# A change to a kernel

A Trainium2 kernel in raw Bass. Each change is traced through the code before it is run; then its result is given, and at the end why.

## The inputs

From the reference program:

~~~python
D_MODEL = 1024
BATCH = 1
SEQ = 256
DEPTH = 2
D_MIX = D_MODEL
HG_WIDTH = D_MIX // 2
HG_HEAD_DIM = 128
HG_HEADS = HG_WIDTH // HG_HEAD_DIM
HG_CHUNK = 64
NSA_WIDTH = D_MIX - HG_WIDTH
NSA_HEAD_DIM = 64
NSA_HEADS = NSA_WIDTH // NSA_HEAD_DIM
NSA_KV_GROUPS = 2
NSA_HPG = NSA_HEADS // NSA_KV_GROUPS
CMP_BLOCK = 32
CMP_STRIDE = 16
CMP_HIDDEN = 128
SLC_BLOCK = 64
SLC_TOPK = 16
SLC_LOCAL = 2
WINDOW = 512
Q_BLOCK = 64
N_BUCKETS = 32
MAX_DISTANCE = 128
D_FF = ((8 * D_MODEL // 3 + 255) // 256) * 256
ALPHA = (2.0 * DEPTH) ** 0.25
BETA = (8.0 * DEPTH) ** -0.25
KV_W = NSA_KV_GROUPS * NSA_HEAD_DIM
SPLIT_SIZES = (HG_WIDTH, HG_WIDTH, HG_WIDTH, HG_WIDTH, NSA_WIDTH, KV_W, KV_W, KV_W, KV_W, KV_W, KV_W, 3 * NSA_HEADS)
D_IN = sum(SPLIT_SIZES)
NEG = -1e30
BIG = 1e9
N_HEADS = 16
HEAD_DIM = 64
A_HEADS = 8
B_HEADS = 8
MOBA_BLOCK = 256
MOBA_TOPK = 3
MOBA_Q_CHUNK = 64
IDX_HEADS = 16
IDX_DIM = 64
DSA_TOPK_MAX = 256
DSA_Q_CHUNK = 128
REL_BUCKETS = 32
D_FF_2 = 2816
def setup_inputs(seed=0):
    out = dict(first_inputs(seed))
    for name, value in second_inputs(seed + 1).items():
        if name != "x":
            out[name + "_2"] = value
    return out
def setup_inputs(seed=0):
    import zlib
    import numpy as np
    out = dict(_drawn_inputs(seed))
    spreads = {}
    factors = {'hg_norm_w': 5.1,
     'cmp_pos_k': 33.812,
     'cmp_pos_v': 7.783,
     'rel_bias': 3.712,
     'idx_k_norm_2': 3.413,
     'ffn_norm_2': 2.725,
     'conv_b_2': 2.748,
     'final_norm_2': 8.002}
    for name, (base, spread) in spreads.items():
        noise = np.random.default_rng([zlib.crc32(name.encode()), seed]).standard_normal(out[name].shape)
        drawn = base * np.exp(spread * noise) if base else spread * noise
        out[name] = jnp.asarray(drawn.astype(out[name].dtype))
    for name, factor in factors.items():
        out[name] = (out[name] * factor).astype(out[name].dtype)
    return out
~~~

## The kernel

This version passes the check below. Parts that the changes do not touch are left out, as marked.

~~~python
from contextlib import ExitStack
import numpy as np
import concourse.bass as bass
from concourse import mybir
ALU = mybir.AluOpType
ACT = mybir.ActivationFunctionType
AX_X = mybir.AxisListType.X
F32 = mybir.dt.float32
F32R = mybir.dt.float32r
U8 = mybir.dt.uint8
P = 128
S = 256
NT = S // P
D = 1024
# ... lines 15 to 18 left out
PIECES = 2 * NT
# ... lines 20 to 29 left out
DH = 64
NC = 15
# ... lines 32 to 37 left out
BUCKETS = 32
BIAS_READS = 6
REV = S + P - 1
CB = 4
CG = (NC + CB - 1) // CB
# ... lines 43 to 48 stand in the diff
def woven(steps):
    out, highs, lows = [], [], []
    for step in steps:
        out.append(step)
        if highs:
            out.append(highs.pop(0))
        if step[0] in ("a", "b", "out") and lows:
            out.append(lows.pop(0))
        name = step[1] if step[0] == "b" else f"out{step[1]}" if step[0] == "out" and step[2:] == (1, 1) else None
        if name is not None:
            out.append(("hi", name, 0))
            highs.append(("hi", name, 1))
            lows += [("lo", name, 0), ("lo", name, 1)]
    return out + highs + lows
def out(r, tt):
# ... lines 64 to 85 stand in the diff
                + [("a", "q0"), ("I", 4), ("b", "q0"), ("I", 5), ("a", "k0"), ("I", 6), ("b", "k0"), ("I", 7)]
                + [("S", 0), ("a", "q1"), ("choose", 0, 4), ("b", "q1"), ("S", 1), ("T", 0)]
                + [("a", "k1"), ("V", 0), ("choose", 0, 4), ("b", "k1"), ("S", 2), ("T", 1)]
                + [("a", "q2"), ("V", 1), ("choose", 1, 4), ("b", "q2"), ("S", 3), ("T", 2)]
                + [("a", "k2"), ("V", 2), ("choose", 1, 4), ("unsel",), ("b", "k2"), ("T", 3)])
    else:
        lead = (halves("q0", "k0")
                + [("S", 0), ("a", "q1"), ("b", "q1"), ("S", 1), ("T", 0)]
                + [("a", "k1"), ("V", 0), ("b", "k1"), ("S", 2), ("T", 1)]
                + [("a", "q2"), ("V", 1), ("b", "q2"), ("S", 3), ("T", 2)]
                + [("a", "k2"), ("V", 2), ("b", "k2"), ("T", 3)])
    return woven([("phase", "tiles")] + lead
                 + [("a", "v2"), ("S", 4), ("V", 3), ("b", "v2"), ("T", 4), ("a", "q3"), ("S", 5), ("V", 4), ("b", "q3")]
                 + [("T", 5), ("a", "k3"), ("V", 5), ("oT", 0), ("b", "k3"), ("a", "v3"), ("S", 6), ("oT", 1), ("b", "v3")]
                 + [("phase", "out")] + out(0, 0) + [("T", 6), ("S", 7)] + out(1, 0) + [("V", 6), ("oT", 2), ("T", 7)]
                 + [("phase", "out1")] + out(0, 1) + [("V", 7)] + out(1, 1) + [("oT", 3)] + out(2, 0))
# ... lines 102 to 108 left out
    for step in plan(l):
# ... lines 110 to 128 left out
def plan_uses(l, closing):
    uses = []
    for step in plan(l):
        kind = step[0]
        if kind == "phase":
            uses.append((None, step[1]))
        elif kind in ("a", "b"):
            if (kind == "b") == closing:
                uses.append(((l, step[1]), "D"))
        elif kind == "hid":
            if step[1:] == ((1, 1) if closing else (0, 0)):
                uses.append(((l, "hid"), "X"))
        elif kind in ("S", "T", "I"):
            uses += [((l, kind, i), kind) for i in pair(step[1])]
        elif kind == "V":
            if step[1] % 2 == 0 and not closing:
                uses.append(((l, "V", step[1] // 2), "V"))
# ... lines 146 to 156 stand in the diff
    "norm": {"N": [0, 1, 2, 3]},
}
def bank_uses(closing=False):
    uses = [(None, "levels"), ((0, "hi0"), "D"), ((0, "hi1"), "D"), (("cmpbias",), "X"), (("biasrow",), "X")]
    for l in range(LAYERS):
        uses += [(None, "levels" if l < 2 else "tiles")] + plan_uses(l, closing) + [(None, "norm")]
        mid, end = norm_after(l)
        uses += behind_norm(mid, [(l, "head", j) for j in range(HEAD)], closing)
        uses += [((l, "up", j), "N") for j in [HEAD] + list(range(HEAD)) + list(range(HEAD + 1, FT))]
        if l < LAYERS - 1:
            uses += behind_norm(4 if end == 3 else end, [(l + 1, name) for name in HEAD_TILES[l + 1]], closing)
    return uses
def bank_slots():
    taken, turn, slots, phase = [0] * 8, {}, {}, None
    for key, kind in bank_uses():
        if key is None:
            phase = kind
            continue
        ring = BANKS[phase][kind]
        at = turn.get(tuple(ring), 0)
        turn[tuple(ring)] = at + 1
        b = ring[at % len(ring)]
# ... lines 179 to 195 stand in the diff
    return first + (second + tiles if closing else tiles + second)
def tail(l, kind):
    last = 3 if kind == "out" else FT // 2 - 1
    return [(l, f"{kind}{j}") for j in range(last - TAIL + 1, last + 1)]
def norm_tail(l, kind):
# ... lines 201 to 203 left out
def turned(key):
    return key is not None and key[1:2] in (("xT",), ("oT",))
def build(nc, a):
    stream = stream_order()
    tile_no = {key: i for i, key in enumerate(stream)}
    full_no = {key: i for i, key in enumerate(k for k, kind in bank_uses(True) if k is not None and kind != "V")}
    slots = bank_slots()
    turned_no = {key: i for i, key in enumerate(k for k, _ in bank_uses() if turned(k))}
    assert len(slots) == len(full_no) + 4 * LAYERS and len(tile_no) == len(stream)
    with ExitStack() as ctx:
        def sb(name, shape, dt=F32):
            return ctx.enter_context(nc.sbuf_tensor(name, shape, dt))
        def sem(name):
            return ctx.enter_context(nc.semaphore(name))
# ... lines 218 to 222 left out
        res = sb("res", [P, NT, D])
# ... lines 224 to 232 left out
        hg_mask = sb("hg_mask", [P, len(HALVES), P], U8)
# ... lines 234 to 252 left out
        gates = sb("gates", [P, NT, 24])
# ... lines 254 to 257 left out
        hid = sb("hid", [P, 30])
# ... lines 259 to 261 left out
        with nc.sbuf_tensor("arena", [P, ARENA], F32) as arena:
# ... lines 263 to 273 left out
            assert used[0] <= ARENA, used
            return arena[:, used[0] - n:used[0]]
        f_t, q_t, k_t, dec0, dec1, lev0, lev1 = [take(D) for _ in range(7)]
        dec, lev = [dec0, dec1], [lev0, lev1]
        b_t = dec1
# ... lines 279 to 285 stand in the diff
        v_sw = take(512).rearrange("p (t c) -> p t c", t=NT)
        s_hg = take(D)
        blk = [res[:, i, 512:512 + CMP_KT * 30].rearrange("p (k g n) -> p k g n", k=CMP_KT, g=2) for i in range(2)]
        o_hg = [dec[0][:, 0:512], dec[0][:, 512:1024]]
        o_sq = [dec[1][:, 0:512], dec[1][:, 512:1024]]
        vc8 = res[:, 0, 512:1024].rearrange("p (h d) -> p h d", d=DH)
        cl = res[:, 1, 512:512 + NT * 8 * NC].rearrange("p (t h n) -> p t h n", t=NT, h=8)
        cpT = res[:, 1, 768:768 + 2 * P].rearrange("p (t c) -> p t c", t=NT)
        used[0] = 0
        take(2 * HSLOTS * S)
        h_full = [take(S) for _ in range(2)]
        gate_a = [take(S) for _ in range(2)]
        cval = [take(S) for _ in range(2)]
        cgate = [take(S) for _ in range(2)]
        used[0] += D
        head_rows = [take(2 * S) for _ in range(HEAD)]
# ... lines 302 to 327 left out
        scratch = nc.dram_tensor("bias_rows", (24, REV), F32, kind="Internal").ap()
# ... lines 329 to 341 left out
        bank_full = sem("bank_full")
# ... lines 343 to 362 left out
        diff_done = sem("diff_done")
        decay_done = sem("decay_done")
        level_done = sem("level_done")
        product_done = sem("product_done")
        picked = sem("picked")
# ... lines 368 to 373 stand in the diff
        exp_done = sem("exp_done")
        pv_done = sem("pv_done")
        acc_full = sem("acc_full")
        acc_drained = sem("acc_drained")
        sum_done = sem("sum_done")
# ... lines 379 to 394 left out
        def bank_of(key):
            return bank[:, slots[key][0], :]
        def wait_full(eng, key):
            eng.wait_ge(bank_full, full_no[key] + 1)
        def wait_drained(eng, key):
            eng.wait_ge(bank_drained[slots[key][0]], slots[key][1] + 1)
        def drained(key):
            return bank_drained[slots[key][0]], 1
        def steps(eng, s):
            n = [0]
            def step(ins):
                n[0] += 1
                ins.then_inc(s, 1)
# ... lines 408 to 436 left out
        def split_high(act, i, h):
# ... lines 438 to 444 left out
            act.activation(w_hi[:, i % PARTS, half_tile(h)], raw[:, i % SLOTS, half_tile(h)],
                           ACT.Copy).then_inc(w_hi_done, 1)
# ... lines 447 to 459 left out
        def turned_high(act, key, part):
            wait_full(act, key)
            act.activation(part, bank_of(key).rearrange("p (i t) -> p i t", i=part.shape[1]),
                           ACT.Copy).then_inc(a_hi_done, 1)
        def turned_low(dve, key, part, high):
            dve.wait_ge(a_hi_done, turned_no[key] + X_PARTS + 1)
            dve.tensor_tensor(part, bank_of(key).rearrange("p (i t) -> p i t", i=part.shape[1]), high.bitcast(F32),
                              ALU.subtract).then_inc(*drained(key))
# ... lines 468 to 474 left out
        def bc_mid(ap, n):
            return ap.unsqueeze(1).to_broadcast([ap.shape[0], n, ap.shape[1]])
# ... lines 477 to 484 left out
        def attn_io(l, i):
            half, h = head_of(l, i)
# ... lines 487 to 498 left out
        NLEV = len(HALVES)
        def level_banks(v):
            return bank[:, 4 + 2 * (v % 2):6 + 2 * (v % 2), :].rearrange("p b c -> p (b c)")
# ... lines 502 to 505 left out
        def _(sp):
# ... lines 507 to 525 left out
            for dst, name in ((one_hot_c, "one_hot_c"), (rel_c, "rel_c"), (one_hot[0:BUCKETS, :], "one_hot"),
# ... lines 527 to 529 left out
                sp.dma_start(dst, a[name]).then_inc(start_in, 16)
            load(SLOTS)
            load(SLOTS + 1)
            for dst, name in ((pos[:, :, :, :], "pos"), (head_blocks[:, :], "head_blocks"), (w2[:, :, :], "w2"),
                              (cmp_on[:, :, :], "cmp_on"), (ident[:, :], "ident"), (gnorm[:, :, :], "gnorm"),
                              (idx_norm[:, :], "idx_norm")):
                sp.dma_start(dst, a[name]).then_inc(consts_in, 16)
# ... lines 537 to 542 left out
            for g in range(BIAS_READS):
                heads = slice(g * 24 // BIAS_READS, (g + 1) * 24 // BIAS_READS)
                src = bass.AP(scratch.tensor, heads.start * REV, [[1, P], [REV, 24 // BIAS_READS], [1, S]])
                sp.dma_start(bias_t[:, heads, :], src).then_inc(bias_in, 16)
# ... lines 547 to 554 left out
            for tt in range(NT):
                sp.wait_ge(normed, 8 * PIECES + piece(tt, 1))
                sp.dma_start(a["out"][:, tt, :], res[:, tt, :]).then_inc(out_sem, 16)
# ... lines 558 to 561 left out
        def _(pe):
# ... lines 563 to 567 left out
            def close_bank(ins):
                ins.then_inc(bank_full, 1)
# ... lines 570 to 637 left out
            def level(l, v):
                half = HALVES[v]
                if l * NLEV + v >= 2:
                    pe.wait_ge(picked, l * NLEV + v - 1)
                if v == 0:
# ... lines 643 to 645 left out
                    wait_drained(pe, (l, "hq1"))
                    lhs, rhs = k_t, q_t
                else:
                    pe.wait_ge(level_done, l * (NLEV - 1) + v)
# ... lines 650 to 659 left out
                mm.then_inc(product_done, 1)
            def compress(l, i, part):
                b = open_bank((l, "hid")) if (i, part) == (0, 0) else bank_of((l, "hid"))
                pe.wait_ge(consts_in, CONSTS)
                wait_drained(pe, (l, "kcvc"))
# ... lines 665 to 671 left out
            def compressed(l):
                b = open_bank((l, "kcv"))
                wait_drained(pe, (l, "hid"))
# ... lines 675 to 677 left out
            def compressed_scores(l, odd):
                wait_drained(pe, (l, "kcv"))
                wait_drained(pe, (l, "nq0"))
                wait_drained(pe, (l, "nq1"))
# ... lines 682 to 696 left out
            def compressed_values(l, tt):
                b = open_bank((l, "co", tt))
                wait_drained(pe, (l, "cT"))
                close_bank(pe.matmul(b[:, :], cpT[:, tt, :], vc8[:, :, :].rearrange("p h d -> p (h d)"),
                                     start=True, stop=True))
            def hgrn_values(l, tt):
                b = open_bank((l, "ho", tt))
                pe.wait_ge(picked, (l + 1) * NLEV)
# ... lines 705 to 731 left out
            def values(l, m):
                wait_drained(pe, (l, value_tile(l, 2 * m)))
                group = (l, "V", m // 2)
                b = open_bank(group) if m % 2 == 0 else bank_of(group)
                for i in pair(m):
                    val = attn_io(l, i)[4]
                    wait_drained(pe, (l, "T", i))
                    pt = pT[:, i % 2, :]
                    o0, o1 = [b[:, tt * S + i % 4 * DH:tt * S + (i % 4 + 1) * DH] for tt in range(NT)]
                    pe.matmul(o0, pt[:, 0:P], val(0), start=True, stop=True)
                    pe.matmul(o1, pt[:, P:2 * P], val(0), start=True, stop=False)
                    pe.matmul(o1, pt[:, 2 * P:3 * P], val(1), start=False, stop=True).then_inc(pv_done, 1)
# ... lines 744 to 753 left out
            def turn_outputs(l, r):
                if l < 2 and r < 2:
                    for tt in range(NT):
                        wait_drained(pe, (l, "ho", tt))
                else:
                    wait_drained(pe, (l, "V", (2 * r - 3) if l < 2 else r))
                    if l < 2:
                        for tt in range(NT):
                            wait_drained(pe, (l, "co", tt))
                b = open_bank((l, "oT", r))
                for i in range(2):
                    for tt in range(NT):
                        if l < 2 and r < 2:
                            src = o_hg[tt][:, r * S + i * P:r * S + (i + 1) * P]
                        elif l < 2:
                            src = res[:, tt, (r - 2) * S + i * P:(r - 2) * S + (i + 1) * P]
                        else:
                            src = res[:, tt, r * S + i * P:r * S + (i + 1) * P]
                        mm = pe.transpose(b[:, i * S + tt * P:i * S + (tt + 1) * P], src, ident[:, :])
                close_bank(mm)
            def add_rows(key, left, tt, hf, first, last):
                w = [part.rearrange("p (k c) -> p k c", k=2) for part in weights(key)]
                for kk in range(2):
                    mm = products(bank[:, 4 + 2 * tt + hf, :],
                                  [part[:, kk, tt * P:(tt + 1) * P] for part in left],
                                  [part[:, kk, hf * 512:(hf + 1) * 512] for part in w],
                                  first and kk == 0, last and kk == 1)
                if last:
                    mm.then_inc(acc_full, 1)
                elif (tt, hf) == (NT - 1, 1):
# ... lines 784 to 789 stand in the diff
                for r, tt, hf in rest(l):
                    add_output(l, r, tt, hf)
                x_transposes(norm_after(l)[0], 0)
            def add_tail(l, lefts, norm):
                keys = tail(l, "down")
                for tt in range(NT):
                    for i, (key, left) in enumerate(zip(keys, lefts)):
# ... lines 797 to 800 left out
                        for hf in range(2):
                            add_rows(key, left, tt, hf, False, i == TAIL - 1)
                if norm == 4:
                    x_transposes(norm, 0)
            def turn_heads(l):
                for j in range(HEAD):
                    b = open_bank((l, "up", j))
                    wait_drained(pe, (l, "head", j))
                    for c in range(2):
                        for tt in range(NT):
                            src = tt * S + c * P
# ... lines 812 to 814 left out
            def feed_forward(l):
                for kind, j in ffn_order():
# ... lines 817 to 823 left out
                    elif j < FT // 2 - TAIL:
# ... lines 825 to 827 left out
                        for tt in range(NT):
                            for hf in range(2):
                                add_rows((l, f"down{j}"), hidden(j), tt, hf, j == 0, False)
                end = norm_after(l)[1]
                add_tail(l, [hidden(j) for j in range(FT // 2 - TAIL, FT // 2)], 4 if end == 3 else end)
            def hidden(j):
                i = 2 * j % HSLOTS
# ... lines 835 to 843 stand in the diff
            first_rows()
            half_of_tile((0, "hi0"), True)
            for name in HEAD_TILES[0][1:]:
                half_of_tile((0, name), False)
                half_of_tile((0, name), True)
            pe.wait_ge(start_in, STARTS)
            b = open_bank(("cmpbias",))
            for tt in range(NT):
                for g in range(CG):
                    at = S - 1 + tt * P - 16 * CB * g - 31
                    c = (tt * CG + g) * CB * 8
                    mm = pe.matmul(b[:, c:c + CB * 8], one_hot_c[:, at:at + P], rel_c[:, :],
# ... lines 856 to 860 left out
            for l in range(LAYERS):
                if l > 0:
                    heads = [(l, name) for name in HEAD_TILES[l]]
                    behind_norm_tiles({1: 1, 2: 4, 3: 6}[l], heads, heads)
                for step in plan(l):
# ... lines 866 to 899 left out
                    elif kind == "gtT":
                        wait_drained(pe, (l, "gt"))
# ... lines 902 to 919 left out
        def _(act):
            step = steps(act, act_step)
            def copy_out(key, dst, src=None, scale=1.0):
                wait_full(act, key)
                act.activation(dst, bank_of(key) if src is None else src, ACT.Copy,
                               scale=scale).then_inc(*drained(key))
            def two(ap):
                return ap.rearrange("p (c t) -> p c t", c=2)
            def level_decay(l, v):
                n = l * (NLEV - 1) + v
                half = HALVES[v]
# ... lines 931 to 933 left out
                act.activation(d[:, :, :half], d[:, :, :half], ACT.Exp, scale=-1.0).then_inc(decay_done, 1)
# ... lines 935 to 966 left out
            def up(l, j):
                key = (l, "up", j)
                wait_full(act, key)
                b = bank_of(key)
                if j >= 2:
                    act.wait_ge(h_done, l * FT + j - 1)
                if l < 2:
                    act.activation(gate_a[j % 2], b[:, 0:S], ACT.Silu).then_inc(act_gate, 1)
                else:
                    m = l - 2
                    act.activation(cval[j % 2], b[:, 0:S], ACT.Identity, scale=conv_col[:, m, j, 2:3],
                                   bias=conv_col[:, m, j, 3:4])
                    act.activation(cgate[j % 2], b[:, S:2 * S], ACT.Identity, scale=conv_col[:, m, FT + j, 2:3],
# ... lines 980 to 985 stand in the diff
                if l == 0:
                    act.wait_ge(lb_ready, 1)
                    act.activation(lb_tmp[:, 1, :], lb_tmp[:, 0, :], ACT.Abs)
                step(act.activation(dec[0], f_t, ACT.Abs))
                if l == 0:
# ... lines 991 to 995 left out
            def tile_out(l, name):
                key, i = (l, name), int(name[-1]) if name[-1].isdigit() else 0
                if name[:2] == "hi":
                    copy_out(key, v_hg[:, :, i * S:(i + 1) * S], two(bank_of(key)))
                elif name[:2] == "hf":
                    copy_out(key, f_t[:, i * 512:(i + 1) * 512])
                elif name == "hq0":
                    copy_out(key, q_t[:, 0:512])
                elif name == "hq1":
                    copy_out(key, q_t[:, 512:1024])
                elif name[:2] == "nq":
                    copy_out(key, nq[:, 2 * i:2 * i + 2, :], two(bank_of(key)), scale=-(DH ** -0.5))
                elif name == "kskw":
                    if l == 0:
                        act.wait_ge(rows_out, 16)
                    wait_full(act, key)
                    for kv, dst in enumerate((ks2, kw2)):
                        for g in range(2):
                            for lo in (0, DH):
                                ins = act.activation(dst[lo:lo + DH, g, :],
# ... lines 1016 to 1023 stand in the diff
                if l == 1:
                    act.wait_ge(gap_done, 1)
                    step(act.activation(dec[0], dec[0], ACT.Abs))
                    step(act.activation(dec[0], dec[0], ACT.Exp, scale=-1.0))
                    act.activation(dec[0], dec[0], ACT.Ln, bias=1.0).then_inc(softplus2_done, 1)
                act.wait_ge(kdiff_done, l + 1)
                act.activation(k_t, k_t, ACT.Exp).then_inc(k_done, 1)
            def qkv_out(l, name):
                key, j = (l, name), int(name[-1])
                src = two(bank_of(key))
                if name[:2] == "qi":
                    copy_out(key, qi[:, 2 * j:2 * j + 2, :], src)
                elif name[0] == "q":
                    copy_out(key, q2[:, 2 * j:2 * j + 2, :], src, scale=-(DH ** -0.5))
                elif name[0] == "k":
                    copy_out(key, k2[:, 2 * j:2 * j + 2, :], src)
                else:
                    copy_out(key, v2[:, :, j * S:(j + 1) * S], src)
            def probs(l, m):
                for i in pair(m):
                    half, h = head_of(l, i)
# ... lines 1045 to 1048 left out
                    act.activation(e[:, S:TRI], e[:, S:TRI], ACT.Exp, scale=-1.0,
                                   bias=mxn[:, half, 0, h:h + 1],
                                   accum_out=esum[:, half, 0, h:h + 1]).then_inc(exp_done, 1)
            def hidden_out(l):
# ... lines 1053 to 1055 left out
                for g in range(2):
                    src = bank_of(key)[:, 32 + g * NC:32 + (g + 1) * NC]
                    ins = act.activation(hid_v[:, 4 * g:4 * g + 4, 0:NC], bc_mid(src, 4), ACT.Gelu_apprx_tanh)
                ins.then_inc(*drained(key))
            def hgrn_squares(l, tt):
# ... lines 1061 to 1064 left out
                for h in range(HG_HEADS):
                    ins = act.activation(o_sq[tt][:, h * P:(h + 1) * P], bank_of(key)[:, h * P:(h + 1) * P],
# ... lines 1067 to 1071 left out
            def index_keys(l):
                key = (l, "kwT")
                wait_full(act, key)
                for tt in range(NT):
                    ins = act.activation(small[:, tt, 0:80], bank_of(key)[:, tt * 80:(tt + 1) * 80], ACT.Copy)
                ins.then_inc(*drained(key))
# ... lines 1078 to 1083 left out
            def index_relu(l, m):
                for i in pair(m):
# ... lines 1086 to 1089 left out
                    act.activation(relu[i % 2], bank_of(key)[:, 0:TRI], ACT.Relu,
                                   scale=DH ** -0.5).then_inc(*drained(key))
            for i in range(X_PARTS):
                act.wait_ge(x_in[i], 16)
                act.activation(a_hi[:, 2 * i:2 * i + 2, :], xT0[:, 2 * i:2 * i + 2, :], ACT.Copy).then_inc(a_hi_done, 1)
# ... lines 1095 to 1101 left out
            for l in range(LAYERS):
# ... lines 1103 to 1105 left out
                for step_ in plan(l):
                    kind = step_[0]
                    if kind == "b":
                        (tile_out if l < 2 else qkv_out)(l, step_[1])
                    elif kind == "hi":
                        split_half_behind(act, (l, step_[1]), split_high, step_[2])
                    elif kind == "gates":
# ... lines 1113 to 1121 stand in the diff
                        probs(l, step_[1])
                    elif kind == "I":
                        index_relu(l, step_[1])
                    elif kind == "oT":
                        turned_high(act, (l, "oT", step_[1]), mixed_part(l, step_[1])[0])
                    elif kind == "hid" and step_[1:] == (1, 1):
                        hidden_out(l)
                    elif kind == "gt":
                        key = (l, "gt")
                        wait_full(act, key)
                        act.activation(gate_rows, bank_of(key)[0:24, 0:S], ACT.Exp, scale=-1.0).then_inc(*drained(key))
                    elif kind == "cs" and step_[1] == 1:
                        act.wait_ge(cmp_logit, l + 1)
                        act.activation(cl[:, :, :, :], cl[:, :, :, :], ACT.Exp, scale=-1.0).then_inc(cmp_exp, 1)
                    elif kind == "ho":
# ... lines 1137 to 1148 left out
        def _(dve):
            step = steps(dve, dve_step)
            def level_product(l, v):
                n = l * (NLEV - 1) + v
                half = HALVES[v]
                dve.wait_ge(decay_done, n)
                if n > 2:
                    dve.wait_ge(product_done, l * NLEV + v - 1 if v > 2 else l * NLEV)
                d, o = blocks(dec[v % 2], half), blocks(lev[v % 2], half)
                dve.tensor_tensor(o[:, :, :half], d[:, :, :half], blocks(k_t, half)[:, :, :half], ALU.mult)
                dve.tensor_tensor(o[:, :, half:], d[:, :, half:], blocks(q_t, half)[:, :, half:],
                                  ALU.mult).then_inc(level_done, 1)
            def pick(l, v):
                dve.wait_ge(product_done, l * NLEV + v + 1)
# ... lines 1163 to 1173 stand in the diff
                    key = (l, "S", i)
                    wait_full(dve, key)
                    if i >= LBUFS:
                        wait_full(dve, (l, "T", i - LBUFS))
                    b, o = bank_of(key), lbuf[:, i % LBUFS, :]
# ... lines 1179 to 1192 left out
                    dve.nop().then_inc(*drained(key))
            def probs_turned(l, m):
                for i in pair(m):
# ... lines 1196 to 1199 left out
                    dve.tensor_copy(pT[:, i % 2, :], bank_of(key)[:, 0:TRI]).then_inc(*drained(key))
            def mix(l, g):
                dve.wait_ge(exp_done, l * HEADS + 4 * g + 4)
                half, h = head_of(l, 4 * g)
# ... lines 1204 to 1209 left out
                if l < 2 and g == 2:
                    for tt in range(NT):
                        wait_drained(dve, (l, "co", tt))
# ... lines 1213 to 1215 left out
                if l < 2 and g > 0:
                    step(dve.tensor_tensor(mixed.rearrange("p t (h d) -> p t h d", h=4), ps, w, ALU.mult))
                    dve.tensor_tensor(res[:, :, c], res[:, :, c], mixed, ALU.add).then_inc(*drained(key))
                elif l < 2:
                    dve.tensor_tensor(res[:, :, c].rearrange("p t (h d) -> p t h d", h=4), ps, w,
                                      ALU.mult).then_inc(*drained(key))
                else:
                    dve.tensor_tensor(res[:, :, g * S:(g + 1) * S].rearrange("p t (h d) -> p t h d", h=4), ps, w,
                                      ALU.mult).then_inc(*drained(key))
# ... lines 1225 to 1229 left out
            def norm(n, tt):
                st = nstat[:, tt, :]
                for hf in range(2):
                    c = half_rows(hf)
                    at = sum_of(n) * PIECES + piece(tt, hf)
                    rows = (res if n < 4 else x)[:, tt, c]
                    if n == 4:
                        dve.wait_ge(normed, normed_by(3, tt, hf))
                    else:
                        dve.wait_ge(acc_full, at)
# ... lines 1240 to 1242 left out
                        if 0 < n < 4:
                            dve.wait_ge(normed, normed_by(n - 1, tt, hf))
# ... lines 1245 to 1247 left out
                        else:
                            dve.tensor_tensor(rows, x[:, tt, c], acc, ALU.add).then_inc(acc_drained, 1)
                        dve.wait_ge(acc_drained, at)
                    ins = dve.bn_stats(st[:, 6 * hf:6 * hf + 6], rows)
# ... lines 1252 to 1300 left out
            def up(l, j):
# ... lines 1302 to 1304 left out
                if l < 2:
                    dve.wait_ge(act_gate, l * FT + j + 1)
                    dve.tensor_tensor(full, gate_a[j % 2], b[:, S:2 * S], ALU.mult).then_inc(*drained(key))
                    wait_drained(dve, key)
                else:
                    m = l - 2
                    dve.wait_ge(conv_in, m * FT + j + 1)
                    for tap in (1, 0):
                        lag = 2 - tap
                        for i, c in enumerate((cval[j % 2], cgate[j % 2])):
                            ins = dve.scalar_tensor_tensor(
# ... lines 1316 to 1319 left out
                    ins.then_inc(conv_done, 1)
                    dve.wait_ge(conv_done, m * FT + j + 1)
                    dve.nop().then_inc(*drained(key))
# ... lines 1323 to 1343 left out
            def start():
# ... lines 1345 to 1350 left out
                for tt in range(NT):
                    src = bank_of(key)[:, tt * CG * CB * 8:tt * CG * CB * 8 + NC * 8].rearrange("p (n h) -> p h n", h=8)
                    ins = dve.tensor_tensor(cmp_bias[:, tt, :, :], src, bc_mid(cmp_off[:, tt, :], 8), ALU.add)
                ins.then_inc(*drained(key))
# ... lines 1355 to 1358 left out
                dve.nop().then_inc(*drained(key))
            def hgrn_logs(l):
# ... lines 1361 to 1366 left out
                dve.tensor_tensor(k_t, b_t, f_t, ALU.subtract).then_inc(kdiff_done, 1)
            def hgrn_sums(l):
# ... lines 1369 to 1374 left out
                for h in range(HG_HEADS):
                    ins = dve.tensor_tensor_scan(f_t[:, h * S:(h + 1) * S], ones[:, 0:1].to_broadcast([P, S]),
                                                 b_t[:, h * S:(h + 1) * S], 0.0, ALU.mult, ALU.add)
                ins.then_inc(cumsum_done, 1)
            def hgrn_start(l, v):
                if v == 1:
                    dve.wait_ge(k_done, l + 1)
                    wait_drained(dve, (l, "hq0"))
                    wait_drained(dve, (l, "hq1"))
# ... lines 1384 to 1390 left out
            def blocks_out(l):
                key = (l, "kcvc")
                wait_full(dve, key)
                for i in range(2):
                    for g in range(2):
                        for par in range(2):
                            at = i * S + par
                            full = bank_of(key)
                            base = full[g * DH:(g + 1) * DH, at:at + 1]
                            src = bass.AP(base.tensor, base.offset,
                                          [list(base.ap[0]), [2, CMP_KT], [16, NC]])
                            lo = par * DH
                            ins = dve.tensor_tensor(blk[i][lo:lo + DH, :, g, :], src,
                                                    bc_last(pos[lo:lo + DH, l, i, :], NC), ALU.add)
                ins.then_inc(*drained(key))
            def compressed_out(l):
# ... lines 1407 to 1409 left out
                dve.tensor_tensor(vc8[:, :, :], bc_mid(bank_of(key)[:, DH:2 * DH], 8),
                                  bc_last(head_blocks[:, :], DH), ALU.mult).then_inc(*drained(key))
            def gates_out(l):
# ... lines 1413 to 1415 left out
                dve.tensor_scalar(gf, bank_of(key)[:, 0:48], 1.0, None, ALU.add).then_inc(*drained(key))
                wait_drained(dve, key)
                step(dve.reciprocal(gf, gf))
            def compressed_logits(l, odd):
                key = (l, "cs", odd)
                wait_full(dve, key)
                src = bank_of(key)[:, 0:P].rearrange("p (t j n) -> p t j n", t=NT, j=4)[:, :, :, 0:NC]
                for tt in range(NT):
                    ins = dve.tensor_tensor(cl[:, tt, odd::2, :], src[:, tt, :, :],
                                            cmp_bias[:, tt, odd::2, :], ALU.add)
                ins.then_inc(*drained(key))
            def compressed_probs(l):
                wait_drained(dve, (l, "cs", 0))
                wait_drained(dve, (l, "cs", 1))
# ... lines 1430 to 1435 left out
                for tt in range(NT):
                    ins = dve.tensor_tensor(cmx[:, 2, 8 * tt:8 * tt + 8], cmx[:, 1, 8 * tt:8 * tt + 8],
# ... lines 1438 to 1440 left out
                for tt in range(NT):
                    ins = dve.tensor_tensor(cp[:, tt, :, 0:NC], cl[:, tt, :, :], bc_mid(cmp_on[:, tt, :], 8),
                                            ALU.mult)
                ins.then_inc(cmp_prob, 1)
            def hgrn_out(l):
# ... lines 1446 to 1448 left out
                for tt in range(NT):
                    key = (l, "ho", tt)
                    for h in range(HG_HEADS):
                        c = slice(h * P, (h + 1) * P)
                        ins = dve.scalar_tensor_tensor(o_hg[tt][:, c], bank_of(key)[:, c],
                                                       stat[:, 8 + 4 * tt + h:9 + 4 * tt + h], g_hg[:, tt, c],
                                                       ALU.mult, ALU.mult)
                    ins.then_inc(*drained(key))
# ... lines 1457 to 1478 left out
            for l in range(LAYERS):
# ... lines 1480 to 1483 left out
                for step_ in plan(l):
                    kind = step_[0]
                    if kind == "b" and l < 2:
                        tile_out(l, step_[1])
                    elif kind == "lo":
                        split_half_behind(dve, (l, step_[1]), split_low, step_[2])
                    elif kind == "logs":
                        hgrn_logs(l)
                    elif kind == "sums":
                        hgrn_sums(l)
# ... lines 1494 to 1500 stand in the diff
                        logits(l, step_[1])
                    elif kind == "T":
                        probs_turned(l, step_[1])
                    elif kind == "V" and step_[1] % 2 == 1:
                        mix(l, step_[1] // 2)
                    elif kind == "I":
                        index_sums(l, step_[1])
                    elif kind == "choose":
                        if step_[1:] == (0, 4):
                            dve.wait_ge(relu_used, 16)
                        choose(step_[1], step_[2])
                    elif kind == "unsel":
                        dve.tensor_scalar(unsel, score, 1.5 * NEG, -NEG, ALU.is_gt, ALU.mult).then_inc(unsel_done, 1)
                    elif kind == "oT":
                        high, low = mixed_part(l, step_[1])
# ... lines 1516 to 1524 left out
                    elif kind == "cT":
                        key = (l, "cT")
                        wait_full(dve, key)
                        dve.tensor_copy(cpT[:, :, :].rearrange("p t c -> p (t c)"),
                                        bank_of(key)[:, 0:2 * P]).then_inc(*drained(key))
                    elif kind == "co":
                        key = (l, "co", step_[1])
                        wait_full(dve, key)
                        rows = res[:, step_[1], :]
                        wait_drained(dve, (l, "V", 1))
                        dve.tensor_tensor(rows[:, 0:S], rows[:, 0:S], bank_of(key)[:, 0:S], ALU.add)
                        dve.tensor_copy(rows[:, S:2 * S], bank_of(key)[:, S:2 * S]).then_inc(*drained(key))
# ... lines 1537 to 1548 left out
        def _(pool):
            step = steps(pool, pool_step)
            pool.memset(s_hg, 0.0).then_inc(zeroed, 1)
# ... lines 1552 to 1563 left out
            for l in range(2):
                pool.wait_ge(cumsum_done, l + 1)
                for v in range(1, NLEV):
                    n = l * (NLEV - 1) + v
                    half = HALVES[v]
                    if v > 2:
                        pool.wait_ge(level_done, n - 2)
                    src = blocks(f_t, half)
                    mid = src[:, :, half - 1:half].to_broadcast([P, D // (2 * half), 2 * half])
                    pool.tensor_tensor(blocks(dec[v % 2], half), src, mid, ALU.subtract).then_inc(diff_done, 1)
                wait_full(pool, (l, "hid"))
# ... lines 1575 to 1582 stand in the diff
                ins.then_inc(g_scaled, 1)
                next_gains(2 * l + 1, a["ln2_g"][l], a["ln2_b"][l])
                if l == 1:
                    pool.dma_start(gain4, a["rms_g"][0].partition_broadcast(P)).then_inc(gain4_in, 16)
                    pool.dma_start(w_idx_in, a["w_idx"]).then_inc(w_idx_loaded, 16)
# ... lines 1588 to 1601 left out
            for h in range(16):
                ins = pool.tensor_tensor(bias_t[:, 8 + h, :], bias_t[:, 8 + h, :],
                                         neglog, ALU.add)
            ins.then_inc(bias_log, 1)
# ... lines 1606 to 1625 left out
    for v, half in enumerate(HALVES):
# ... lines 1627 to 1650 left out
def layout(i):
    cols = {}
    for l in range(2):
        w = i["w_in"][l]
        at = dict(zip(("hq", "hf", "hi", "hg", "nq", "kc", "vc", "ks", "vs", "kw", "vw", "gt"),
# ... lines 1656 to 1724 left out
~~~

## The check

Each version is built for the chip and then run in the instruction-level simulator with its race detector on. The run must end, and the outputs must be finite and agree with the reference within bounds. A version can fail by a data race, a semaphore race, a deadlock, NaN or inf, wrong values, a read of memory that it has not written, or a refusal by the build. The simulator fills memory that was never written with NaN and refuses most reads of bytes that still belong to an earlier tile.

## Change 1, to the kernel above

~~~diff
--- before.py
+++ after.py
@@ -43,6 +43,7 @@
 LBUFS = 4
 HALVES = [0, 128, 64, 32, 16, 8, 4, 2, 1]
 TRI = S + P
+BY_BLOCKS = (128, 64, 32)
 HEAD_TILES = {0: ["hi0", "hi1"], 1: ["hi0", "hi1"], 2: ["v0", "v1"], 3: ["v0", "v1"]}
 def halves(*names):
     return [(half, name) for name in names for half in ("a", "b")]
@@ -64,22 +65,25 @@
     return [("out", r, tt, hf) for hf in range(2)]
 def plan(l):
     if l < 2:
-        levels = ([("level", 0), ("b", "nq0"), ("level", 1), ("a", "kcvc"), ("level", 2), ("b", "kcvc"), ("level", 3)]
-                  if l == 0 else
-                  [("b", "nq0"), ("level", 0), ("a", "kcvc"), ("level", 1), ("b", "kcvc"), ("level", 2), ("level", 3)])
-        return woven(halves("hf0", "hf1") + [("a", "hq0"), ("gates",), ("b", "hq0"), ("logs",), ("a", "hq1"), ("sums",), ("b", "hq1")]
-                     + [("a", "kskw"), ("decay", 1), ("b", "kskw"), ("decay", 2), ("a", "nq0")] + levels
-                     + [("a", "vsvw"), ("hid", 0, 0), ("level", 4), ("b", "vsvw"), ("hid", 0, 1), ("level", 5)]
-                     + [("a", "hg0"), ("hid", 1, 0), ("level", 6), ("b", "hg0"), ("hid", 1, 1), ("level", 7)]
-                     + [("a", "hg1"), ("kcv",), ("level", 8), ("b", "hg1"), ("gt",), ("phase", "heads")]
-                     + [("S", 0), ("gtT",), ("ho", 0), ("ho", 1), ("a", "nq1"), ("S", 1), ("T", 0)]
-                     + [("b", "nq1"), ("V", 0), ("S", 2), ("T", 1), ("ho_out",), ("oT", 0), ("oT", 1), ("V", 1), ("S", 3)]
-                     + [("phase", "out")] + out(0, 0) + [("T", 2), ("cs", 0), ("cs", 1)]
-                     + out(1, 0) + [("V", 2), ("S", 4), ("T", 3), ("cT",), ("S", 5), ("V", 3), ("phase", "out1")]
-                     + out(0, 1) + [("T", 4), ("co", 0), ("co", 1), ("S", 6), ("V", 4)]
-                     + out(1, 1) + [("T", 5), ("oT", 2), ("S", 7), ("V", 5)]
-                     + out(2, 0) + [("T", 6), ("T", 7), ("V", 6), ("V", 7)]
-                     + [("out", 2, 1, 0), ("oT", 3), ("out", 2, 1, 1)])
+        lead = halves("hf0", "hf1") + [("a", "hq0"), ("gates",), ("b", "hq0"), ("logs",), ("a", "hq1")]
+        if l == 0:
+            levels = ([("sums",), ("b", "hq1"), ("a", "kskw"), ("decay", 1), ("b", "kskw"), ("decay", 2)]
+                      + [("a", "nq0"), ("level", 0), ("b", "nq0"), ("level", 1), ("a", "kcvc"), ("level", 2), ("b", "kcvc")]
+                      + [("level", 3), ("a", "hg0"), ("level", 4), ("b", "hg0"), ("level", 5), ("gt",), ("a", "hg1")])
+        else:
+            levels = ([("b", "hq1"), ("sums",), ("a", "kskw"), ("b", "kskw"), ("decay", 1), ("a", "nq0"), ("decay", 2)]
+                      + [("b", "nq0"), ("level", 0), ("a", "kcvc"), ("level", 1), ("b", "kcvc"), ("level", 2)]
+                      + [("a", "hg0"), ("level", 3), ("b", "hg0"), ("level", 4), ("gt",), ("a", "hg1"), ("level", 5)])
+        levels += ([("level", 6), ("hid", 0, 0), ("hid", 0, 1), ("b", "hg1"), ("level", 7), ("a", "vsvw"), ("silu",)]
+                   + [("level", 8), ("hid", 1, 0), ("hid", 1, 1), ("phase", "heads"), ("ho", 0), ("ho", 1)])
+        return woven(lead + levels + [("b", "vsvw"), ("kcv",), ("gtT",), ("S", 0), ("a", "nq1"), ("S", 1), ("ho_out",)]
+                     + [("b", "nq1"), ("T", 0), ("phase", "out"), ("S", 2), ("oT", 0), ("oT", 1), ("out", 0, 0, 0)]
+                     + [("V", 0), ("T", 1), ("out", 0, 0, 1), ("S", 3), ("V", 1), ("out", 1, 0, 0), ("T", 2), ("S", 4)]
+                     + [("phase", "out1"), ("out", 1, 0, 1), ("V", 2), ("cs", 0), ("cs", 1), ("T", 3), ("out", 0, 1, 0)]
+                     + [("S", 5), ("V", 3), ("out", 0, 1, 1), ("T", 4), ("cT",), ("S", 6), ("out", 1, 1, 0), ("V", 4)]
+                     + [("T", 5), ("co", 0), ("co", 1), ("out", 1, 1, 1), ("oT", 2), ("S", 7), ("V", 5), ("T", 6)]
+                     + [("out", 2, 0, 0), ("V", 6), ("T", 7), ("out", 2, 0, 1), ("V", 7), ("out", 2, 1, 0), ("oT", 3)]
+                     + [("out", 2, 1, 1)])
     if l == 2:
         lead = ([("kw",)] + halves("qi0") + [("kwT",)] + halves("qi1") + [("kiT",)]
                 + [("a", "qi2"), ("I", 0), ("b", "qi2"), ("I", 1), ("a", "qi3"), ("I", 2), ("b", "qi3"), ("I", 3)]
@@ -146,11 +150,11 @@
         elif kind in ("kcv", "gt", "gtT", "cT", "kw", "kwT", "kiT"):
             uses.append(((l, kind), "X"))
         elif kind in ("cs", "co", "ho", "oT"):
-            uses.append(((l, kind, step[1]), "O" if kind == "oT" else "X"))
+            uses.append(((l, kind, step[1]), {"oT": "O", "ho": "H"}.get(kind, "X")))
     return uses
 BANKS = {
-    "levels": {"D": [0, 1], "X": [2, 3]},
-    "heads": {"D": [0], "S": [1, 5], "T": [2, 6], "V": [3], "X": [7, 4], "O": [7, 6]},
+    "levels": {"D": [1, 0], "X": [2, 3]},
+    "heads": {"D": [0], "S": [1, 5], "T": [2, 6], "V": [3], "X": [6, 2], "H": [7, 4], "O": [7, 4]},
     "tiles": {"D": [0, 4], "I": [2, 6, 3, 7], "S": [1, 5], "T": [2, 6], "V": [3], "X": [7], "O": [7, 6]},
     "out": {"S": [0, 1, 2, 6, 7], "T": [0, 1, 2, 6, 7], "V": [3], "X": [0, 1, 2, 6, 7], "O": [0, 1, 2, 6, 7]},
     "out1": {"S": [0, 1, 2], "T": [0, 1, 2], "V": [3], "X": [0, 1, 2], "O": [0, 1, 2]},
@@ -179,17 +183,11 @@
         slots[key] = (b, taken[b])
         taken[b] += 1
     return slots
-def upper_keys(l, name):
-    slots, found = bank_slots(), {}
-    for key, kind in plan_uses(l, False):
-        if key is None:
-            if kind == name:
-                break
-            continue
-        b, n = slots[key]
-        if b in {"out": (4, 5), "out1": (6, 7)}[name]:
-            found[b] = key
-    return list(found.values())
+def before_output(l, b):
+    slots = bank_slots()
+    uses = plan_uses(l, False)
+    uses = uses[:uses.index((None, "out" if b < 6 else "out1"))]
+    return [key for key, _ in uses if key is not None and slots[key][0] == b][-1]
 def behind_norm(n, heads, closing):
     first, second = [[((n, "xT", tt, q), "N") for q in range(2)] for tt in range(NT)]
     tiles = [(key, "N") for key in heads]
@@ -279,7 +277,7 @@
         mixed = lev0[:, 0:512].rearrange("p (t c) -> p t c", t=NT)
         s_cross = take(512)
         v_hg = take(D).rearrange("p (t c) -> p t c", t=NT)
-        g_hg = f_t.rearrange("p (t c) -> p t c", t=NT)
+        g_hg = res[:, :, 0:512]
         nq = take(D).rearrange("p (j t) -> p j t", j=4)
         ks2 = take(512).rearrange("p (g t) -> p g t", g=2)
         kw2 = take(512).rearrange("p (g t) -> p g t", g=2)
@@ -368,6 +366,7 @@
         cmp_logit = sem("cmp_logit")
         cmp_exp = sem("cmp_exp")
         cmp_prob = sem("cmp_prob")
+        silu_hg = sem("silu_hg")
         g_scaled = sem("g_scaled")
         hg_rstd = sem("hg_rstd")
         logit_done = sem("logit_done")
@@ -784,6 +783,8 @@
                     mm.then_inc(rows_used, 1)
             def add_output(l, r, tt, hf):
                 wait_drained(pe, (l, "oT", r))
+                if r == 0:
+                    wait_drained(pe, before_output(l, 4 + 2 * tt + hf))
                 add_rows((l, f"out{r}"), mixed_part(l, r), tt, hf,
                          r == 0, r == 3)
             def rest_of_output(l):
@@ -835,9 +836,8 @@
                 return h_hi[:, i:i + 2, :], h_lo[:, i:i + 2, :]
             def phase(l, name):
                 if name in ("out", "out1"):
-                    for key in upper_keys(l, name):
-                        wait_drained(pe, key)
-                elif l < 2:
+                    return
+                if l < 2:
                     pe.wait_ge(picked, (l + 1) * NLEV)
                 if l > 0:
                     pe.wait_ge(acc_drained, 2 * l * PIECES)
@@ -980,6 +980,19 @@
                                    bias=conv_col[:, m, FT + j, 3:4]).then_inc(conv_in, 1)
                     act.wait_ge(conv_done, m * FT + j + 1)
                     act.activation(gate_a[j % 2], cgate[j % 2], ACT.Silu).then_inc(silu_done, 1)
+            def pick_blocks(l, v):
+                half = HALVES[v]
+                act.wait_ge(product_done, l * NLEV + v + 1)
+                act.wait_ge(picked, l * NLEV + v)
+                src = level_banks(v)
+                if half == P:
+                    ins = act.activation(s_cross, src[:, 0:512], ACT.Copy)
+                else:
+                    src, dst = [ap.rearrange("p (n t) -> p n t", t=P) for ap in (src, s_hg)]
+                    for at in range(0, P, 2 * half):
+                        rows, cols = slice(at, at + half), slice(at + half, at + 2 * half)
+                        ins = act.activation(dst[rows, :, cols], src[rows, :, cols], ACT.Copy)
+                ins.then_inc(picked, 1)
             def hgrn_gates(l):
                 wait_drained(act, (l, "hf0"))
                 wait_drained(act, (l, "hf1"))
@@ -1016,8 +1029,7 @@
                                                      bank_of(key)[g * DH:(g + 1) * DH, kv * S:(kv + 1) * S], ACT.Copy)
                     ins.then_inc(*drained(key))
                 elif name[:2] == "hg":
-                    wait_full(act, key)
-                    act.activation(g_hg[:, :, i * S:(i + 1) * S], two(bank_of(key)), ACT.Silu).then_inc(*drained(key))
+                    copy_out(key, g_hg[:, :, i * S:(i + 1) * S], two(bank_of(key)))
                 elif name == "vsvw":
                     copy_out(key, v_sw[:, :, :], two(bank_of(key)))
             def hgrn_keys(l):
@@ -1113,9 +1125,15 @@
                         hgrn_gates(l)
                     elif kind == "sums":
                         hgrn_keys(l)
+                    elif kind == "silu":
+                        for i in range(2):
+                            wait_drained(act, (l, f"hg{i}"))
+                        act.activation(g_hg[:, :, :], g_hg[:, :, :], ACT.Silu).then_inc(silu_hg, 1)
                     elif kind == "decay":
                         level_decay(l, step_[1])
                     elif kind == "level":
+                        if HALVES[step_[1]] in BY_BLOCKS:
+                            pick_blocks(l, step_[1])
                         if 1 <= step_[1] <= NLEV - 3:
                             level_decay(l, step_[1] + 2)
                     elif kind == "S":
@@ -1163,11 +1181,8 @@
                 if v > 0:
                     dve.wait_ge(picked, l * NLEV + v)
                 src = level_banks(v)
-                if HALVES[v] == P:
-                    dve.tensor_copy(s_cross, src[:, 0:512]).then_inc(picked, 1)
-                else:
-                    dve.copy_predicated(s_hg.rearrange("p (n t) -> p n t", t=P), bc_mid(hg_mask[:, v, :], 8),
-                                        src.rearrange("p (n t) -> p n t", t=P)).then_inc(picked, 1)
+                dve.copy_predicated(s_hg.rearrange("p (n t) -> p n t", t=P), bc_mid(hg_mask[:, v, :], 8),
+                                    src.rearrange("p (n t) -> p n t", t=P)).then_inc(picked, 1)
             def logits(l, m):
                 for i in pair(m):
                     half, h, _, _, _, bh, indexed = attn_io(l, i)
@@ -1494,7 +1509,8 @@
                     elif kind == "decay":
                         hgrn_start(l, step_[1])
                     elif kind == "level":
-                        pick(l, step_[1])
+                        if HALVES[step_[1]] not in BY_BLOCKS:
+                            pick(l, step_[1])
                         if 1 <= step_[1] <= NLEV - 3:
                             level_product(l, step_[1] + 2)
                     elif kind == "S":
@@ -1575,8 +1591,7 @@
                 if l > 0:
                     pool.wait_ge(normed, 2 * l * PIECES)
                 load_gains(a["ln1_g"][l], a["ln1_b"][l])
-                for i in range(2):
-                    wait_drained(pool, (l, f"hg{i}"))
+                pool.wait_ge(silu_hg, l + 1)
                 for tt in range(NT):
                     g3 = g_hg[:, tt, :].rearrange("p (h v) -> p h v", h=HG_HEADS)
                     ins = pool.tensor_tensor(g3, g3, bc_mid(gnorm[:, l, :], HG_HEADS), ALU.mult)
~~~

### Trace

1. The hunks in order.
 - BY_BLOCKS = (128, 64, 32) is added.
 - plan(l) for l < 2 is reordered: hg0/hg1 move ahead of vsvw, a "silu" step is new, "heads" and ho come earlier, and out steps are interleaved singly.
 - ho moves to bank kind H. Levels D becomes [1, 0]; heads X is [6, 2], H and O are [7, 4].
 - upper_keys becomes before_output(l, b).
 - g_hg moves from f_t to res[:, :, 0:512].
 - Semaphore silu_hg is new.
 - add_output waits per bank for r == 0, and phase returns early for "out"/"out1".
 - ACT gains pick_blocks for v = 1, 2, 3.
 - hg tiles are copied plain, with one Silu later.
 - ACT dispatch gains silu and pick_blocks.
 - DVE pick keeps only the predicated copy and skips v = 1..3.
 - Pool waits silu_hg.

2. Levels D ring, layer 0: hi0→1, hi1→0, hf0→1, hf1→0, hq0→1, hq1→0, kskw→1, nq0→0, kcvc→1, hg0→0, hg1→1, vsvw→0. Layer 1 starts at an even turn, so hf0→1 again. X: cmpbias 2, biasrow 3, gt 2, hid 3. In heads: ho0→7, ho1→4, kcv→6, gtT→2, S0..S3→1, 5, 1, 5, nq1→0, T0→2, T1→6. Levels themselves use banks 4 to 7 outside the slots. Can ho, kcv or S meet a level read? ("phase", "heads") precedes ho and executes `pe.wait_ge(picked, (l + 1) * NLEV)`, so all nine picks are done. For l = 1 the acc_drained wait still follows it.

3. Is nq1 in bank 0 stuck behind vsvw? PE closes vsvw after ho1; ACT handles hid, ho0, ho1, then `copy_out` of vsvw, all fed by earlier PE steps. PE then opens nq1. T0/T1 need gtT (bank 2) and kcv (bank 6) drained; DVE reaches both before S 0. No cycle shows there.

4. Phase "out" shares ring [0,1,2,6,7]: S4→0, S5→1, oT0→2, oT1→6, T2→7, T3→0, S6→1, S7→2, T4→6, T5→7, S8→0, S9→1. T2 needs ho0 (bank 7) drained, which ho_out does earlier. Ring [0,1,2] in out1: cs0→0, cs1→1, T6→2, T7→0, S10→1, S11→2, T8→0, T9→1, cT→2, S12→0, S13→1, T10→2, T11→0, co0→1, co1→2, oT2→0, S14→1, S15→2. Each predecessor is drained by a DVE or ACT step standing earlier in the plan.

5. Accumulator banks: the phase-wide waits are gone. Which wait covers the first write? `wait_drained(pe, before_output(l, 4 + 2 * tt + hf))` for r == 0. Bank 4 gives ho1, bank 5 gives S3; before out1, bank 6 gives T4 and bank 7 gives T5. out 0 comes before out 1 for every (tt, hf), so r = 1 inherits it. For l >= 2 the D, S, T and O rings also put keys in 4 to 7. One key suffices, since opening the last key required its predecessor's drain. The early return also drops acc_drained at out, but "heads" or "tiles" already waited for it.

6. Attention buffers. lbuf: logits i waits for T(i-4) full. S 2 follows T 0, S 3 follows T 1, S 4 follows T 2, S 7 follows T 5. pT has two slots: V 0 precedes T 1, V 3 precedes T 4, V 4 precedes T 5, V 6 precedes T 7. The V group in bank 3 reopens at V 2 after mix(0) at V 1. oT 2 follows V 3 and both co; oT 3 follows V 7. These orders are all satisfiable.

7. picked is now incremented by two engines. Can a wait be met by the wrong increment? ACT v = 1 waits `picked >= l*NLEV + 1`, set by DVE's pick 0; v = 2 waits 2, v = 3 waits 3; DVE pick 4 waits 4. Layer 1: product 9 first requires PE past layer 0's full 9 picks, and DVE's pick 0 makes 10. Increments form one chain. PE level 3 waits picked 2, so banks 6, 7 are free of ACT's v = 1 read.

8. Does DVE, no longer picking v = 1, run ahead? At step level 1 it runs level_product(3), which waits product_done 2 before reusing lev1, and decay_done 3. ACT's level_decay(3) follows pick_blocks(1), which needs only PE level 1 and DVE pick 0. Pool's diff 3 needs level_done 1. Middle trip v = 3: ACT pick 3, then decay 5; DVE product 5 waits product_done 4. Last, v = 8: DVE pick alone. No loop of waits.

9. pick_blocks geometry. half = 64: at = 0, rows 0:64, columns 64:128. half = 32: at = 0 and 64, rows 0:32 and 64:96, columns 32:64 and 96:128. level_product puts k in the first half of each block and q in the second, and hgrn_values uses the product with k on rows, so these are the masked cells, if the mask is that block form; its fill lines are left out. half = 128 copies the same 512 columns to s_cross. The PSUM page of the Trainium skill lets ScalarE read PSUM, with different banks free of collision; the start partitions are 0 and 64. PE's hgrn_values waits picked to the end, covering ACT's writes.

10. s_hg was zeroed by Pool under `zeroed`; the DVE wait for that is not printed. ACT's writes come after DVE's pick 0 through picked, so any order DVE had is inherited.

11. g_hg in res[:, :, 0:512]. blk, vc8, cl and cpT all begin at column 512, so no overlap. In layer 1, could ACT's hg0 copy hit layer 0's res readers? The copy waits for hg0's bank_full, whose matmuls used the normalised input derived from res. blk's write to res at kcvc comes still earlier in the plan. Whether unseen lines use res's lower half at the start of layer 0 is not printed.

12. Who reads and overwrites g_hg? ACT copies hg0, hg1, then silu waits both drains and increments silu_hg. Pool waits `silu_hg, l + 1`, scales, increments g_scaled. DVE hgrn_out reads it at ho_out; its opening waits are left out. mix(0), at V 1, and co write res on DVE after ho_out, and PE's transposes of o_hg read dec, not res. V 1 lies behind, with DVE's waits on its own steps between.

13. Pool reaches silu_hg after wait_full hid, which closes after level 8; ACT's silu comes before level 8 and needs neither. DVE's ho_out then waits on Pool, with no return path.

14. Weights: woven still attaches splits to b and to out(r, 1, 1), and each tile still closes at that step; out0 closes before out1. stream_order iterates `plan(l)`, so the hg/vsvw swap carries into the load order. Layer 1's sums after b hq1 only delays ACT's hgrn_keys; level 0 still comes later.

15. Weighing: no printed line gives an unordered access, a cycle or a changed value. The riskiest new access is ACT writing s_hg and s_cross between DVE picks, closed by `act.wait_ge(picked, l * NLEV + v)` together with PE's wait for (l + 1) * NLEV. Second is g_hg in res, closed by bank_full, silu_hg and the Pool chain. The forecast is a pass, with some doubt left by unprinted uses of res and waits.

Verdict before the run: it passes the check (chance of passing: 77 in 100).

### Result

The version passed the check.

## Why change 1 passed

A near version failed with a data race:

~~~text
RaceCondition: Single-core race (core 0)
WRITE(arena) without proper synchronization with prior op READ(arena) which is Pool instruction #18, but this WRITE is only synchronized with Pool instructions through #17.
Prior Instruction I-16607 :  PL TensorTensor wait:S[level_done]>=5 out=[dt.float32@arena_set+4096:[[12288, 128], [1, 1024]]] in=[dt.float32@arena_set:[[12288, 128], [1, 1024]], dt.float32@arena_set+1:[[12288, 128], [4, 256], [0, 4]]] op=AluOpType.subtract  update:S[diff_done]++1
[cut]
~~~

From that version to this one:

~~~diff
--- before.py
+++ after.py
@@ -278,5 +278,5 @@
         s_cross = take(512)
         v_hg = take(D).rearrange("p (t c) -> p t c", t=NT)
-        g_hg = f_t.rearrange("p (t c) -> p t c", t=NT)
+        g_hg = res[:, :, 0:512]
         nq = take(D).rearrange("p (j t) -> p j t", j=4)
         ks2 = take(512).rearrange("p (g t) -> p g t", g=2)
~~~

The weak place is the early `hg0` tile. The new plan closes it after `("level", 4)` in layer 0 and after `("level", 3)` in layer 1, where the kernel before put it after `("level", 6)` in both. Pool still reads `f_t` for the later levels: `src = blocks(f_t, half)`.

The near version kept `g_hg` on `f_t`. The message names a Pool subtract reading the arena from element 0, which is `f_t`, with `mid` at +1 and step 4. So half = 2 and v = 7, and `level_done` >= 5 equals n - 2 for layer 0. Its output at 4096 is `dec1`.

The unsynchronized write is not named. It is likely ACT's copy of `hg0`: at step level 4 ACT has just run `level_decay(l, 6)`, and diff 6 sits just before diff 7, which fits "through #17" against #18. The waits inside `level_decay` are left out.

In the kernel before, `level_decay(l, 8)` ran at level 6 ahead of the Silu that wrote `hg0` into `g_hg` there, so all Pool diffs were behind it.

`g_hg = res[:, :, 0:512]` removes the shared bytes. The res views `blk`, `vc8`, `cl` and `cpT` all lie at column 512 or above. Silu and scaling are ordered by `act.activation(g_hg[:, :, :], g_hg[:, :, :], ACT.Silu).then_inc(silu_hg, 1)` and `pool.wait_ge(silu_hg, l + 1)`. The deciding rule, that a write must be ordered after earlier reads of those bytes, comes from the message.

On a chip. No chip run of this version is shown, and a pass in the simulator leaves that open.

The trace in hindsight. Steps 11 and 12 decided it: g_hg clears `blk`, `vc8`, `cl` and `cpT`, and its copy, Silu and scaling run in a chain. They never say why the buffer had to leave `f_t`, namely Pool's reads up to v = 8, so the main risk was only half closed. Step 15 ranked the `picked` chain above it.

Step 11 is false in "blk, vc8, cl and cpT all begin at column 512": `cpT` is `res[:, 1, 768:768 + 2 * P]` and begins at 768. The conclusion of no overlap stands.

Step 4, and step 5 for banks 6 and 7, give bank numbers that hold for layer 0 only. `turn` is not reset between layers, and layer 0 takes 12 turns of the five-bank ring and 23 of the three-bank ring, so layer 1 starts both rings at bank 2. There S4 takes bank 2 and T2 bank 1, and before out1 bank 6 gives S9 and bank 7 gives S7. The waits are still satisfiable, and `before_output` looks the keys up.

Step 14 is false in "only delays ACT's hgrn_keys": the `sums` step also runs `hgrn_sums(l)` on DVE, whose `cumsum_done` Pool's diffs wait for. Level 0 still comes later.

Steps 9, 10, 11 and 12 rested partly on left-out lines: the mask fill, the `zeroed` wait, uses of the lower half of res, and hgrn_out's opening waits. The pass settles these for the simulator only.

To carry over. When a plan moves a tile's copy-out earlier, check which engines still read the buffer it aliases at the new position, and which earlier step on the copying engine used to order those reads.
